# A change to a kernel

A Trainium2 kernel in raw Bass. Each change is traced through the code before it is run; then its result is given, and at the end why.

## The inputs

From the reference program:

~~~python
D_MODEL = 1024
BATCH = 1
SEQ = 512
DEPTH = 2
CHUNK = 64
N_META = 16
D_FF = 2816
N_BRANCH = 3
BRANCH_W = 512
RW_HEADS = 8
RW_HEAD = 64
RW_LORA_W = 64
RW_LORA_A = 64
RW_LORA_G = 128
RW_COLS = 3 * BRANCH_W + RW_LORA_W + RW_LORA_A + RW_LORA_G
RW_GN_EPS = 64e-5
ML_HEADS = 4
ML_HEAD = 128
ML_CONV = 4
ML_CHUNK = 64
ML_COLS = 4 * BRANCH_W + 2 * ML_HEADS
DSA_HEADS = 8
DSA_HEAD = 64
DSA_LATENT = 128
IDX_HEADS = 8
IDX_HEAD = 64
TOPK_MAX = 256
QBLOCK = 128
DSA_COLS = BRANCH_W + DSA_LATENT + IDX_HEADS * IDX_HEAD + IDX_HEAD + IDX_HEADS
GATE_COLS = N_BRANCH * D_MODEL
N_IN = RW_COLS + ML_COLS + DSA_COLS + GATE_COLS
NORM_EPS = 1e-6
kernel_name = "hybrid_rwkv7_mlstm_dsa_macaron_encoder"
_drawn_inputs = setup_inputs
def setup_inputs(seed: int = 0) -> dict:
    key = jax.random.key(seed)
    ks = iter(jax.random.split(key, 32))
    f32 = jnp.float32
    def nrm(shape, scale):
        return jax.random.normal(next(ks), shape, f32) * scale
    return {
        "x": nrm((BATCH, SEQ, D_MODEL), 1.0),
        "meta_tokens": nrm((N_META, D_MODEL), 1.0),
        "norm_gain": 1.0 + nrm((DEPTH, 6, D_MODEL), 0.02),
        "ffn_w_in": nrm((DEPTH, 2, D_MODEL, 2 * D_FF), D_MODEL ** -0.5),
        "ffn_w_out": nrm((DEPTH, 2, D_FF, D_MODEL), D_FF ** -0.5),
        "w_in": nrm((DEPTH, D_MODEL, N_IN), D_MODEL ** -0.5),
        "rw_mu": jax.random.uniform(next(ks), (DEPTH, RW_COLS), f32),
        "rw_w0": jnp.linspace(-6.5, -1.5, BRANCH_W, dtype=f32) + nrm((DEPTH, BRANCH_W), 0.1),
        "rw_w_up": nrm((DEPTH, RW_LORA_W, BRANCH_W), RW_LORA_W ** -0.5),
        "rw_a0": nrm((DEPTH, BRANCH_W), 0.1),
        "rw_a_up": nrm((DEPTH, RW_LORA_A, BRANCH_W), RW_LORA_A ** -0.5),
        "rw_g_up": nrm((DEPTH, RW_LORA_G, BRANCH_W), RW_LORA_G ** -0.5),
        "rw_k_k": 0.85 + nrm((DEPTH, BRANCH_W), 0.02),
        "rw_k_a": 1.0 + nrm((DEPTH, BRANCH_W), 0.02),
        "rw_r_k": nrm((DEPTH, RW_HEADS, RW_HEAD), 0.1),
        "rw_gn_gain": 1.0 + nrm((DEPTH, BRANCH_W), 0.02),
        "rw_gn_bias": nrm((DEPTH, BRANCH_W), 0.02),
        "ml_conv_w": nrm((DEPTH, ML_CONV, 2 * BRANCH_W), ML_CONV ** -0.5),
        "ml_conv_b": nrm((DEPTH, 2 * BRANCH_W), 0.02),
        "ml_i_bias": nrm((DEPTH, ML_HEADS), 0.1),
        "ml_f_bias": jnp.linspace(3.0, 6.0, ML_HEADS, dtype=f32) + nrm((DEPTH, ML_HEADS), 0.1),
        "ml_norm_gain": 1.0 + nrm((DEPTH, BRANCH_W), 0.02),
        "dsa_kv_norm": 1.0 + nrm((DEPTH, DSA_LATENT), 0.02),
        "dsa_w_uk": nrm((DEPTH, DSA_HEADS, DSA_HEAD, DSA_LATENT), DSA_HEAD ** -0.5),
        "dsa_w_uv": nrm((DEPTH, DSA_HEADS, DSA_LATENT, DSA_HEAD), DSA_LATENT ** -0.5),
        "w_branch": nrm((DEPTH, N_BRANCH, BRANCH_W, D_MODEL), BRANCH_W ** -0.5),
        "w_out": nrm((DEPTH, D_MODEL, D_MODEL), D_MODEL ** -0.5),
    }
def setup_inputs(seed=0):
    import zlib
    import numpy as np
    out = dict(_drawn_inputs(seed))
    spreads = {}
    factors = {'rw_k_k': 3.073,
     'rw_gn_gain': 2.938,
     'ml_conv_b': 2.812,
     'ml_i_bias': 64.0,
     'ml_norm_gain': 2.836,
     'dsa_kv_norm': 3.766}
    for name, (base, spread) in spreads.items():
        noise = np.random.default_rng([zlib.crc32(name.encode()), seed]).standard_normal(out[name].shape)
        drawn = base * np.exp(spread * noise) if base else spread * noise
        out[name] = __import__('jax').numpy.asarray(drawn.astype(out[name].dtype))
    for name, factor in factors.items():
        out[name] = (out[name] * factor).astype(out[name].dtype)
    return out
~~~

## The kernel

This version passes the check below. Parts that the changes do not touch are left out, as marked.

~~~python
import math
from contextlib import ExitStack
import numpy as np
import concourse.bass as bass
from concourse import mybir
F32 = mybir.dt.float32
F32R = mybir.dt.float32r
ALU = mybir.AluOpType
ACT = mybir.ActivationFunctionType
AX = mybir.AxisListType.X
ds = bass.ds
P = 128
D_MODEL, SEQ, N_META, DEPTH, D_FF = 1024, 512, 16, 2, 2816
T = SEQ + N_META
H2 = T // 2
KD = D_MODEL // P
# ... lines 17 to 23 left out
N_IN = C_GATE + 3 * D_MODEL
EPS = 1e-6
# ... lines 26 to 33 left out
G_NORM, G_CONVW, G_CONVB, G_MU, G_W0, G_A0, G_KK, G_KA, G_RK, G_GG, G_GB, G_MLN, G_KVN = (
    0, 48, 80, 88, 102, 106, 110, 114, 118, 122, 126, 130, 134)
G_END = 135
T_R, T_K, T_V, T_WA, T_G = 0, 4, 8, 12, 13
T_MQ, T_MK, T_MV, T_MO = 14, 18, 22, 26
# ... lines 39 to 44 stand in the diff
    def __init__(self, t0):
        self.t0 = t0
        self.a, self.n = (2, H2) if t0 == 0 else (1, T - t0)
# ... lines 48 to 52 left out
class Chain:
    def __init__(self, eng, s):
        self.eng, self.s, self.n, self.base = eng, s, 0, 0
    def __call__(self, ins):
        self.n += 1
        ins.then_inc(self.s, 1)
# ... lines 59 to 66 left out
def build_program(nc, x, meta_tokens, norm_gain, ffn_w_in, ffn_w_out, w_in, rw_mu, rw_w0, rw_w_up,
# ... lines 68 to 71 left out
    with ctx:
# ... lines 73 to 77 left out
        def S(name):
            if name not in named:
                if len(named) == len(signals):
                    signals.append(sem(f"signal{len(signals)}"))
                named[name] = signals[len(named)]
            return named[name]
        def sb(stack, name, shape, dt=F32, side="left"):
            names[name] = names.get(name, 0) + 1
            return stack.enter_context(nc.sbuf_tensor(f"{name}_{names[name]}", shape, dt, side=side))
        PS = ctx.enter_context(nc.psum_tensor("PS", [P, 8, 512], F32))
        h = sb(ctx, "h", [P, KD, T])
        fo = sb(ctx, "fo", [P, KD, T])
        uh = sb(ctx, "u_high", [P, KD, T], F32R)
        ul = sb(ctx, "u_low", [P, KD, T], F32R)
        ssq = nc.alloc_sbuf_tensor_at("ssq", [P, 3, T], F32, offset=nc.sbuf_base - 3 * T * 4)
        ident = sb(ctx, "ident", [P, P])
        ones = sb(ctx, "ones", [P, P])
# ... lines 95 to 101 left out
        dve_own, act_own, pool_own, pe_own = sem("dve_own"), sem("act_own"), sem("pool_own"), sem("pe_own")
# ... lines 103 to 109 left out
        def exact(dst, wh, wl, xh, xl, first, final):
            nc.tensor.matmul(dst, wh, xh, start=first, stop=False)
# ... lines 112 to 121 left out
        def token_sums(src, weights, nw):
            for m in range(4):
                for j, (t0, n) in enumerate(ST_):
                    c = 4 * nw * j + nw * m
                    last = nc.tensor.matmul(PS[0:n, 0, c:c + nw], src(m)[:, t0:t0 + n], weights, start=True, stop=True)
            return last
        def token_sums_out(rq, nw, a, b, op0, op1):
            c = 4 * nw * (len(ST_) - 1)
            n = ST_[-1][1]
            nc.vector.tensor_scalar(rq[:, 0:c], PS[:, 0, 0:c], a, b, op0, op1)
            return nc.vector.tensor_scalar(rq[0:n, c:c + 4 * nw], PS[0:n, 0, c:c + 4 * nw], a, b, op0, op1)
        def token_spread(lhs, m):
# ... lines 134 to 139 stand in the diff
            return ap.rearrange("p (a n) -> p a n", a=2)
        class Params:
            def __init__(self, st):
                self.pa = sb(st, "pa", [P, P])
                self.pb = sb(st, "pb", [P, P])
            def load(self, sp, l):
# ... lines 146 to 152 left out
                for src in (rw_mu, rw_w0, rw_a0, rw_k_k, rw_k_a, None, rw_gn_gain, rw_gn_bias,
                            ml_norm_gain, dsa_kv_norm):
                    if src is None:
# ... lines 156 to 159 left out
                    n = src.shape[-1] // P
                    sp.dma_start(pb[at:at + n, :], src[ds(l, 1)].rearrange("a (k p) -> (a k) p", p=P)
# ... lines 162 to 164 left out
            def turn(self, pe, bank):
                pe.wait_ge(S("params_come"), 13 * 16)
                nc.tensor.transpose(bank[:, 0:G_MU], self.pa[0:G_MU, :], ident[0:G_MU, 0:G_MU])
                n = G_END - G_MU
                nc.tensor.transpose(bank[:, G_MU:G_END], self.pb[0:n, :], ident[0:n, 0:n]
                                    ).then_inc(S("params_turned"), 1)
            def out(self, v, bank):
                v.wait_ge(S("params_turned"), 1)
                nc.vector.tensor_copy(prm[:], bank[:, 0:G_END]).then_inc(S("params"), 1)
        def phase_start(st):
            xt = sb(st, "xt", [P, 5, D_MODEL])
            firstp = Params(st)
            with nc.Block() as block:
# ... lines 178 to 184 left out
                def _(g):
                    own = Chain(g, pool_own)
                    own(g.memset(ident[:], 0.0))
# ... lines 188 to 194 stand in the diff
                        own(g.tensor_copy(eye2[b:b + 64, :], ident[b:b + 64, b:b + 64]))
                    own(g.memset(pairmask[:], 1.0))
                    for b in (0, 64):
# ... lines 198 to 205 left out
                    for kind, (value, step, base) in enumerate(
# ... lines 207 to 216 left out
                def _(pe):
                    pe.wait_ge(S("ident"), 1)
                    for j, (t0, n) in enumerate(QT):
                        pe.wait_ge(S(f"tokens_come{j}"), 16)
                        for q in range(2):
                            if j >= 4:
                                pe.wait_ge(S("h_out"), 2 * (j - 4) + q + 1)
                            for f in range(4):
                                c = (4 * q + f) * P
                                last = nc.tensor.transpose(PS[:, 2 * (j % 4) + q, f * P:f * P + n],
                                                           xt[0:n, j, c:c + P], ident[0:n, 0:n])
# ... lines 228 to 233 stand in the diff
                    nc.vector.memset(ssq[:], 0.0).then_inc(dve_own, 1)
                    for j, (t0, n) in enumerate(QT):
                        for q in range(2):
                            v.wait_ge(S("turned"), 2 * j + q + 1)
                            nc.vector.tensor_copy(h[:, 4 * q:4 * q + 4, t0:t0 + n], PS[:, 2 * (j % 4) + q].rearrange(
                                "p (f n) -> p f n", n=P)[:, :, 0:n]).then_inc(S("h_out"), 1)
                    firstp.out(v, PS[:, 2])
        class Lead:
            def __init__(self, st, ring, pre, banks, later):
# ... lines 243 to 249 stand in the diff
                return prm[:, self.pre + k:self.pre + k + 1]
            def root(self, act, x):
                act.wait_ge(S("recip"), x + 1)
                nc.scalar.activation(self.rq[:, x], self.rq[:, x], ACT.Sqrt).then_inc(S("rsqrt"), 1)
            def scalar(self, act, between=None):
                nc.scalar.activation(self.rq[:, 0], ones[:, 0:8], ACT.Sqrt).then_inc(S("table"), 1)
# ... lines 256 to 260 left out
                for k in range(KD):
                    act.wait_ge(S("h_new"), k + 1)
                    if self.later:
                        nc.scalar.activation(uh[:, k], h[:, k], ACT.Copy, scale=self.gain(k)).then_inc(S("u_high"), 1)
                    if k >= 2:
                        act.wait_ge(S("h_summed"), k - 1)
                    nc.scalar.activation(self.ring[k % 2], h[:, k], ACT.Square).then_inc(S("squares"), 1)
# ... lines 268 to 272 left out
                else:
                    self.root(act, 1)
                    for k in range(KD):
                        act.wait_ge(S("normed"), k + 1)
# ... lines 277 to 287 stand in the diff
                    last = nc.tensor.matmul(self.spread[:, t0:t0 + n],
                                            self.rq[0:n, x, j:j + 1].broadcast_to([n, P]), ident[0:n, 0:n],
                                            start=True, stop=True)
                last.then_inc(S("spread"), 1)
            def occupy(self, pe, count):
# ... lines 293 to 307 stand in the diff
                    last = nc.tensor.matmul(self.wide_sums[:, a], ones[:], self.ring[k % 2][:, a * H2:(a + 1) * H2],
                                            start=k == 0, stop=k == KD - 1)
                last.then_inc(S("h_summed"), 1)
            def factor(self, v, own, x):
# ... lines 312 to 319 stand in the diff
                own = Chain(v, S("norm_own"))
                v.wait_ge(S("table"), 1)
                own(nc.vector.memset(self.rq[:], 1.0))
                v.wait_ge(S("summed"), 1)
                self.factor(v, own, 0)
                v.wait_ge(S("spread"), 1)
                def low(k):
                    v.wait_ge(S("u_high"), k + 1)
                    nc.vector.scalar_tensor_tensor(out=ul[:, k], in0=h[:, k], scalar=self.gain(k),
                                                   in1=uh[:, k].bitcast(F32), op0=ALU.mult, op1=ALU.subtract
# ... lines 330 to 338 stand in the diff
                    low(KD - 1)
                v.wait_ge(S("h_summed"), KD)
                if self.later:
                    own(nc.vector.tensor_scalar(halves(rs[:]), self.wide_sums, 1.0 / D_MODEL, EPS, ALU.mult, ALU.add))
# ... lines 343 to 347 left out
                def subtract(k):
                    v.wait_ge(S("u_high"), k + 1)
                    nc.vector.tensor_tensor(ul[:, k], self.ring[k % 4], uh[:, k].bitcast(F32), ALU.subtract
                                            ).then_inc(S("u_low"), 1)
                for k in range(KD):
                    if k >= 4:
                        v.wait_ge(S("u_low"), k - 3)
                    nc.vector.scalar_tensor_tensor(out=self.ring[k % 4], in0=h[:, k], scalar=self.gain(k),
# ... lines 356 to 360 left out
        def phase_post_norm(st):
            lead = Lead(st, None, None, (4, 6, 0), False)
            with nc.Block() as block:
                @block.scalar
                def _(act):
                    lead.scalar(act)
                @block.tensor
                def _(pe):
                    lead.tensor_post(pe)
                @block.vector
                def _(v):
                    lead.vector(v)
        class Out:
# ... lines 374 to 379 left out
            def put(self, act, m, ready):
# ... lines 381 to 385 left out
                if m >= 2:
                    act.wait_ge(S("added"), max(1, m - 2))
                nc.scalar.activation(cut.of(ssq[:, m % 2]), ps, ACT.Square).then_inc(S("out_squares"), 1)
                nc.scalar.activation(cut.of(fo[:, m]), ps, ACT.Copy, scale=self.gs[:, m:m + 1]
                                     ).then_inc(S("out_put"), 1)
            def add(self, v):
                for m in range(1, KD - 1):
                    v.wait_ge(S("out_squares"), m + 1)
                    if m == 1 and self.cut.t0:
                        nc.vector.memset(ssq[:, 1:3, 0:self.cut.t0], 0.0)
                    if m > 1:
                        v.wait_ge(S("added"), m - 1)
                    t = slice(self.cut.t0, T)
                    nc.vector.tensor_tensor(ssq[:, 2, t], ssq[:, 2, t] if m > 1 else ssq[:, 0, t], ssq[:, m % 2, t],
                                            ALU.add).then_inc(S("added"), 1)
        def phase_ffn(hh, hl, l, which, pre, gain, cut):
            with ExitStack() as st:
# ... lines 403 to 412 left out
                first = [(t, k0) for k0 in (0, 4) for t in range(2)] + [(t, k0) for t in (2, 3) for k0 in (0, 4)]
                out = Out(st, gain, 0.5, S("unit_done"), cut)
                lead = Lead(st, [hid[:, 0], hid[:, 1]], pre, (4, 6, 0), True)
                nextp = Params(st) if which and l + 1 < DEPTH else None
                with nc.Block() as block:
                    @block.sync
                    def _(sp):
                        def load(n, r, src):
                            sp.wait_ge(S("split"), n + 1)
                            sp.sem_inc(S("asked"), 1)
                            sp.dma_start(W[:, r, 0:src.shape[1]], src).then_inc(landed[r], 16)
                        sp.sem_inc(S("split"), R)
                        for n, (t, k0) in enumerate(first):
                            load(n, n % R, wi[:, k0:k0 + 4, t // 2 * P + t % 2 * D_FF:t // 2 * P + t % 2 * D_FF + P])
                        if nextp:
                            nextp.load(sp, l + 1)
# ... lines 429 to 449 left out
                    def _(pe):
# ... lines 451 to 464 left out
                        lead.tensor_post(pe)
                        for k in range(KD):
# ... lines 467 to 472 left out
                            lead.tensor_square(pe, k)
# ... lines 474 to 480 left out
                        for u in range(NOUT):
                            m, (k0, nk) = u // len(PARTS), PARTS[u % len(PARTS)]
                            pe.wait_ge(S("split"), NIN + u + 1 + R)
                            if k0 == 0:
                                if m < 4:
                                    pe.wait_ge(dve_evac, 2 * KF + m + 1)
                                else:
                                    pe.wait_ge(S("out_put"), m - 3)
# ... lines 489 to 493 left out
                                    last = exact(PS[:, 2 * (m % 4) + a, 0:cut.n], WH[:, u % R, k - k0], WL[:, u % R, k - k0],
                                                 hh[:, k, half], hl[:, k, half], k == 0, k == KF - 1)
                            last.then_inc(S("unit_done"), 1)
# ... lines 497 to 505 stand in the diff
                            act.wait_ge(landed[r], 16 * turn + 16)
                            act.wait_ge(S("unit_done"), n + 1)
                            act.sem_inc(S("act_passed"), 1)
                            nc.scalar.activation(WH[:, r, 0:nk], W[:, r, 0:nk], ACT.Copy).then_inc(S("high"), 1)
                        def silu(i, j):
# ... lines 511 to 517 stand in the diff
                        silu(0, 0)
                        with act.Fori(1, NI) as i:
                            for s in range(4):
                                for q in range(2):
# ... lines 522 to 535 left out
                    def _(v):
                        lead.vector(v)
# ... lines 538 to 563 left out
                        out.add(v)
                        if nextp:
                            v.wait_ge(S("gs"), 1)
                            nextp.out(v, PS[:, 0])
# ... lines 568 to 571 left out
        def phase_merge(gates, vg, y_of, mh, ml, ring, l, gain, cut, st):
            R = 4
            W, WH, WL = ring
# ... lines 575 to 590 left out
            at_unit = {u: i for i, u in enumerate(units)}
# ... lines 592 to 596 left out
            with nc.Block() as block:
                @block.sync
                def _(sp):
                    for u, (kind, s, m, k0) in enumerate(units):
# ... lines 601 to 604 left out
                        src = (wb[:, 4 * s:4 * s + 4, m * P:(m + 1) * P] if kind == "b" else
                               wo[:, k0:k0 + 4, m * P:(m + 1) * P] if kind == "o" else
                               wv[:, k0:k0 + 4, C_GATE + s * D_MODEL + m * P:C_GATE + s * D_MODEL + (m + 1) * P])
                        sp.dma_start(W[:, u % R], src).then_inc(landed[u % R], 16)
# ... lines 609 to 650 left out
                def _(pe):
                    for u, (kind, s, m, k0) in enumerate(units):
# ... lines 653 to 663 left out
                        else:
                            if k0 == 0:
# ... lines 666 to 669 left out
                                else:
                                    pe.wait_ge(S("out_put"), m - 3)
                            dst, x, high_, low_, nk = PS[:, 2 * (m % 4):2 * (m % 4) + cut.a, 0:cut.n], k0, mh, ml, KD
                        for j in range(4):
# ... lines 674 to 676 left out
                                pe.wait_ge(S("mixture"), k0 + j + 1)
                            for a in range(cut.a):
                                half = cut.span(a)
# ... lines 680 to 687 stand in the diff
                    own = Chain(v, dve_own)
                    tt = nc.vector.tensor_tensor
                    def y_low(s):
# ... lines 691 to 699 left out
                    for s in (1, 2):
                        y_low(s)
                        for m in range(KD):
# ... lines 703 to 713 left out
                            own(tt(x, x, part[:, q % 2, cut.t0:T], ALU.add))
# ... lines 715 to 717 left out
                    out.add(v)
        def phase_end(st):
            ot = sb(st, "ot", [P, 4, D_MODEL])
# ... lines 721 to 745 left out
        def phase_rwkv(pj, pj_dsa, tok, y_of, l, st):
            s1, s2, s3, s4 = (sb(st, f"rw_s{i}", [P, 4, T]) for i in range(4))
            gup = sb(st, "gup", [P, BW])
            rq = sb(st, "rw_rq", [P, 8 * len(ST_)])
            early = st.enter_context(ExitStack())
            lora = sb(early, "lora", [P, BW])
            th = sb(early, "th", [P, T])
            omka = sb(early, "omka", [P, 4])
            wide = sb(early, "wide", [P, 4, len(ST_), P])
            def widen(wide, name):
                for m in range(4):
                    nc.vector.tensor_copy(
                        wide[:, m].rearrange("p j (b n) -> p j b n", b=2),
                        rq[:].rearrange("p (j c) -> p j c", c=8)[:, :, 2 * m:2 * m + 2].unsqueeze(3)
                        .broadcast_to([P, len(ST_), 2, 64])).then_inc(S(name), 1)
# ... lines 761 to 769 left out
            def chunked(t):
                return t.rearrange("p a n -> p (a n)").rearrange("p (c a t) -> p c a t", a=4, t=CH)
            c_c, b_c, p_c, v_c, bt_c, ct_c = (chunked(t) for t in (s4[:], k_, a_, kh, s1[:], s3[:]))
# ... lines 773 to 779 stand in the diff
            columns = [((0, P * t, P),) for t in ORDER] + [((0, C_DSA + P * t, P),) for t in range(9)] + [
                ((0, C_KIDX, 72), (72, C_IG, 8))]
            dense = Dense(early, w_in[ds(l, 1)].rearrange("a (k p) n -> p (a k) n", p=P), columns, None, (4, 6, 2, 0) + (4, 6) * 10,
# ... lines 783 to 785 left out
            with nc.Block() as block:
                @block.sync
                def _(sp):
                    for u in range(dense.RING):
                        dense.load(sp, u)
                    for dst, src in ((lora[0:64], rw_w_up), (lora[64:P], rw_a_up), (gup[:], rw_g_up)):
                        sp.dma_start(dst, src[ds(l, 1)].rearrange("a k n -> (a k) n")).then_inc(loaded, 16)
# ... lines 793 to 805 left out
                def _(v):
                    own = Chain(v, dve_own)
                    nc.vector.tensor_scalar(omm[:], prm[:, G_MU:G_MU + 14], -1.0, 1.0, ALU.mult, ALU.add
                                            ).then_inc(S("omm"), 1)
                    own(nc.vector.tensor_scalar(omka[:], prm[:, G_KA:G_KA + 4], -1.0, 1.0, ALU.mult, ALU.add))
                    lead.vector(v)
                    own(nc.vector.memset(rq[:], 1.0))
                    v.wait_ge(S("rs"), 1)
                    def scaled(i):
# ... lines 815 to 822 left out
                        bank = dense.bank[i]
                        nc.vector.tensor_tensor(halves(dst), PS[0:n, bank:bank + 2, 0:H2], halves(rs[0:n]), ALU.mult
                                                ).then_inc(S("d_out"), 1)
                    def mix(i):
# ... lines 827 to 829 left out
                        own(nc.vector.scalar_tensor_tensor(
                            out=pj[:, t, 1:T], in0=raw[:, i % RAW, 0:T - 1], scalar=col(G_MU, t), in1=pj[:, t, 1:T],
                            op0=ALU.mult, op1=ALU.add))
# ... lines 833 to 842 left out
                    own(nc.vector.tensor_tensor_scan(fl(s2[:]), fl(s3[:]), fl(s1[:]), 0.0, ALU.mult, ALU.add))
# ... lines 844 to 847 left out
                    own(token_sums_out(rq, 2, 1e-24, 0.0, ALU.max, ALU.add))
                    nc.vector.reciprocal(rq[:], rq[:]).then_inc(S("kappa_recip"), 1)
# ... lines 850 to 858 left out
                    for m in range(4):
                        own(nc.vector.tensor_scalar(s4[:, m], a_[:, m], col(G_KA, m), omka[:, m:m + 1],
                                                    ALU.mult, ALU.add))
                    own(nc.vector.tensor_tensor(k_, k_, s4[:], ALU.mult))
# ... lines 863 to 884 left out
                def _(act):
# ... lines 886 to 891 left out
                    def decay(dst, src, scale):
                        nc.scalar.activation(dst, src, ACT.Exp, scale=scale).then_inc(S("decays"), 1)
# ... lines 894 to 908 left out
                    lead.scalar(act, first_high)
# ... lines 910 to 933 left out
                    nc.scalar.activation(s4[:], kh, ACT.Square).then_inc(S("kappa_squares"), 1)
# ... lines 935 to 945 left out
                    nc.scalar.activation(rq[:], rq[:], ACT.Sqrt).then_inc(S("kappa_rsqrt"), 1)
# ... lines 947 to 954 left out
                def _(pe):
# ... lines 956 to 963 left out
                    def spread_out(m):
# ... lines 965 to 967 left out
                        for j, (t0, n) in enumerate(ST_):
# ... lines 969 to 973 left out
                    lead.tensor_post(pe)
                    dense.leading_pair(pe, S("u_low"), lead.tensor_square)
# ... lines 976 to 989 left out
                    token_sums(lambda m: s4[:, m], per_parity, 2).then_inc(S("kappa_sums"), 1)
# ... lines 991 to 997 left out
                    for j, (t0, n) in enumerate(QT):
# ... lines 999 to 1002 left out
            early.close()
# ... lines 1004 to 1029 left out
            with nc.Block() as block:
                @block.vector
                def _(v):
                    own = Chain(v, dve_own)
                    tt = nc.vector.tensor_tensor
                    def add_inputs(p, c):
# ... lines 1036 to 1038 left out
                        tt(state[:], sps, nn[:, c], ALU.add).then_inc(S("state"), 1)
                    nc.vector.memset(state[:], 0.0).then_inc(S("state"), 1)
                    for g in range(NG):
# ... lines 1042 to 1049 left out
                        own(tt(za[:], sg[:, s, :, 0], eye2[:].unsqueeze(1).broadcast_to([P, GC, 64]), ALU.add))
# ... lines 1051 to 1057 left out
                        own(tt(zb[:], zps, za[:], ALU.add))
# ... lines 1059 to 1062 left out
                        tt(za[:], zps, zb[:], ALU.add).then_inc(S("powers"), 1)
                        v.wait_ge(S("last_factor"), g + 1)
                        tt(zb[:], zps, za[:], ALU.add).then_inc(S("inverse"), 1)
# ... lines 1066 to 1074 left out
                        for c in range(GC):
                            tt(qp[:, c].rearrange("p (a t) -> p a t", a=4), zps[:, c].rearrange("p (a t) -> p a t", a=4),
                               tokens(r_, g, c), ALU.add)
                        v.wait_ge(S("decayed"), GC * (g + 1))
                        own(tt(mm[:].rearrange("p c a n -> p c (a n)"), mm[:].rearrange("p c a n -> p c (a n)"),
                               PS[:, 0:GC, 0:256], ALU.add))
# ... lines 1081 to 1084 left out
                def _(act):
                    copy = lambda dst, src: nc.scalar.activation(dst, src, ACT.Copy)
# ... lines 1087 to 1091 left out
                    for g in range(NG):
# ... lines 1093 to 1107 left out
                        if g < KD:
                            act.wait_ge(S("u_scaled"), g + 1)
                            nc.scalar.activation(normed[:], normed[:], ACT.Copy, scale=lead.gain(g)
# ... lines 1111 to 1134 left out
                def _(pe):
                    def both(dst, lhs, rhs, start=True, stop=True):
                        for sl in PAR:
                            last = nc.tensor.matmul(dst(sl), lhs(sl), rhs(sl), start=start, stop=stop,
                                                    skip_group_check=True)
# ... lines 1140 to 1155 left out
                    for g in range(NG):
# ... lines 1157 to 1170 left out
                        for c in range(GC):
                            whole = lambda t, sl: t[sl, GC * g + c].rearrange("p a t -> p (a t)")
                            for k, src in enumerate((p_c, v_c, bt_c, ct_c)):
                                last = both(lambda sl: tps[sl, c, k], lambda sl: whole(src, sl), lambda sl: eye2[sl])
# ... lines 1175 to 1232 left out
            with nc.Block() as block:
# ... lines 1234 to 1237 left out
                def _(v):
                    own = Chain(v, dve_own)
# ... lines 1240 to 1252 left out
                    def joined(m):
                        v.wait_ge(S("scaled"), m + 1)
                        v.wait_ge(S("bonus_out"), m + 1)
                        stt(out=y[:, m], in0=y[:, m], scalar=col(G_GG, m), in1=s1[:, m], op0=ALU.mult, op1=ALU.add
                            ).then_inc(S("joined"), 1)
                    def gated(m):
                        v.wait_ge(S("joined"), m + 1)
                        v.wait_ge(S("gates"), m + 1)
                        stt(out=halves(y[:, m]), in0=halves(y[:, m]), scalar=col(G_GB, m), in1=pair(G_PAIR[m]),
                            op0=ALU.add, op1=ALU.mult).then_inc(S("gated"), 1)
                    bonus_terms(0)
                    for m in range(4):
                        v.wait_ge(S("sum_y"), m + 1)
                        stt(out=halves(y[:, m]), in0=pair(m), scalar=-1.0 / 64, in1=halves(y[:, m]),
                            op0=ALU.mult, op1=ALU.add).then_inc(S("centred"), 1)
# ... lines 1268 to 1271 left out
                    own(token_sums_out(rq, 2, 1.0 / 64, GN_EPS, ALU.mult, ALU.add))
                    nc.vector.reciprocal(rq[:], rq[:]).then_inc(S("var_recip"), 1)
# ... lines 1274 to 1285 left out
                def _(act):
# ... lines 1287 to 1290 left out
                    nc.scalar.activation(rq[:], rq[:], ACT.Sqrt).then_inc(S("var_rsqrt"), 1)
                @block.tensor
                def _(pe):
                    def sums(src, weights, q, name):
                        for a in range(2):
                            last = nc.tensor.matmul(pair(q)[:, a], weights, src[:, a * H2:(a + 1) * H2],
                                                    start=True, stop=True)
                        last.then_inc(S(name), 1)
                    def squares(m):
                        pe.wait_ge(S("y_squares"), m + 1)
                        for j, (t0, n) in enumerate(ST_):
# ... lines 1302 to 1305 left out
                    def bonus(m):
                        pe.wait_ge(S("bonus_terms"), m + 1)
                        sums(s2[:, m], half_ones[:], B_PAIR[m], "bonus")
                    def spread_out(m):
                        for j, (t0, n) in enumerate(ST_):
                            for b in range(2):
                                c = 8 * j + 2 * m + b
                                last = nc.tensor.matmul(spread(S_PAIR[m])[64 * b:64 * b + 64, t0:t0 + n],
                                                        rq[0:n, c:c + 1].broadcast_to([n, 64]), ident[0:n, 0:n],
                                                        start=True, stop=True)
                        last.then_inc(S("var_spread"), 1)
                    def gates(m):
                        sums(pj[:, T_G], gup[:, m * P:(m + 1) * P], G_PAIR[m], "gates")
                    for m in range(4):
                        sums(y[:, m], half_ones[:], m, "sum_y")
# ... lines 1321 to 1340 left out
        class Dense:
            UK = 4
            def __init__(self, st, wv, columns, put, banks, pair=False, ring=None, ahead=(), cut=WHOLE, size=3):
                self.RING = size
                if ring:
                    self.W, self.WH, self.WL = ring
# ... lines 1347 to 1354 left out
                self.bank = [banks[t % len(banks)] for t in range(self.tiles)]
                self.freed = [max([x + 1 for x in range(t) if self.bank[x] == self.bank[t]], default=0)
# ... lines 1357 to 1398 left out
            def product(self, u, j):
                r, (t, k0) = u % self.RING, self.order[u]
                k = k0 + j
                bank = self.bank[t]
                m = sum(n for _, _, n in self.columns[t])
                for a in range(self.cut.a):
                    half = self.cut.span(a)
                    last = exact(PS[0:m, bank + a, 0:self.cut.n], self.WH[:, r, j, 0:m], self.WL[:, r, j, 0:m],
# ... lines 1407 to 1429 left out
            def after(self, act, given, whole=True, upto=None):
                while whole and KD * (self.emptied + 1) <= given:
                    t = self.emptied
                    act.wait_ge(S("d_unit"), self.per * (t + 1))
                    bank = self.bank[t]
                    self.put(act, t, PS[:, bank:bank + self.cut.a, 0:self.cut.n]).then_inc(S("d_out"), 1)
# ... lines 1436 to 1439 left out
        def phase_dsa(pj, tok, of_ml, y_of, l, st):
# ... lines 1441 to 1457 left out
            NQ = len(QT)
# ... lines 1459 to 1476 left out
            with nc.Block() as block:
# ... lines 1478 to 1487 left out
                def _(pe):
                    def index(j, hd):
                        t0, n = QT[j + 1]
# ... lines 1491 to 1499 left out
                    def logits(j, hd):
                        t0, n = QT[j]
# ... lines 1502 to 1510 left out
                    def turn(j, hd):
                        n = QT[j][1]
# ... lines 1513 to 1516 left out
                        for m in list(range(1, j + 1)) + [0]:
                            if m == 0 and j == NQ - 1:
                                pe.wait_ge(S("y"), e // 2)
                            k0, kn = QT[m]
# ... lines 1521 to 1523 left out
                    def values(j, a):
                        n = QT[j][1]
# ... lines 1526 to 1529 left out
                        for m in range(j + 1):
                            k0, kn = QT[m]
                            for b in range(2):
                                hd = 2 * a + b
                                last = nc.tensor.matmul(PS[64 * b:64 * b + 64, 5, 0:n], vh[0:kn, m, 64 * hd:64 * hd + 64],
                                                        pt[0:kn, b, m, 0:n], start=m == 0, stop=m == j,
                                                        skip_group_check=True)
                        last.then_inc(S("value_made"), 1)
                    pe.wait_ge(S("ckv_squares"), 1)
                    for a in range(2):
                        last = nc.tensor.matmul(PS[:, a, 0:H2], ones[:], sq[:, a * H2:(a + 1) * H2],
# ... lines 1541 to 1555 left out
                    for j, (t0, n) in enumerate(QT):
# ... lines 1557 to 1562 left out
                    for j, (t0, n) in enumerate(QT):
# ... lines 1564 to 1583 left out
                def _(act):
                    def relus(j, hd):
                        s, q = j * H + hd, hd % 2
                        n1, nk1 = QT[j + 1][1], sum(QT[j + 1])
# ... lines 1588 to 1592 left out
                    def exponentials(j, hd):
                        n, nk = QT[j][1], sum(QT[j])
# ... lines 1595 to 1599 left out
                    def probabilities(j, hd):
                        n, nk = QT[j][1], sum(QT[j])
# ... lines 1602 to 1606 left out
                    def turned_out(j, hd):
                        n = QT[j][1]
# ... lines 1609 to 1618 left out
                    def values_out(j, a):
                        t0, n = QT[j]
# ... lines 1621 to 1633 left out
                    for j, (t0, n) in enumerate(QT):
# ... lines 1635 to 1663 left out
                def _(v):
                    own = Chain(v, dve_own)
                    assert TOPK == 16 * H
                    def scores(j):
                        n, nk = QT[j][1], sum(QT[j])
                        for hd in range(H):
# ... lines 1670 to 1674 left out
                            else:
                                own(nc.vector.scalar_tensor_tensor(
                                    out=score[0:n, 0:nk], in0=relu[0:n, q, 0:nk], scalar=wi[0:n, j, hd:hd + 1],
                                    in1=score[0:n, 0:nk], op0=ALU.mult, op1=ALU.add))
# ... lines 1679 to 1740 left out
        def phase_mlstm(pj, vg, tok, gates, y_of, ring, l, cut, st):
            H = 4
            MQ, MK, MO = 0, 4, 8
            NS = len(ST_)
# ... lines 1745 to 1759 left out
            rq = sb(st, "ml_rq", [P, 4 * len(ST_)])
# ... lines 1761 to 1774 left out
            OUT_FIRST, OUT_REST = PS[:, 3, 0:P], (PS[:, 4], PS[:, 5])
            SCORE_BANK = (0, 2, 0, 1, 2)
            sums = lambda hd: OUT_REST[hd % 2][:, 0:4 * NS]
# ... lines 1778 to 1789 left out
            with nc.Block() as block:
                @block.sync
                def _(sp):
                    for c, src in enumerate((ml_i_bias, ml_f_bias)):
                        sp.dma_start(ibf[:, c:c + 1], src[ds(l, 1)].rearrange("a h -> h a")).then_inc(loaded, 16)
# ... lines 1795 to 1797 left out
                def _(pe):
# ... lines 1799 to 1809 left out
                    def values(e):
# ... lines 1811 to 1821 left out
                        last.then_inc(S("summed"), 1)
                    def column_sums(dst, src, hd, name):
                        for j, (t0, n) in enumerate(ST_):
                            last = nc.tensor.matmul(dst[0:n, 4 * j + hd:4 * j + hd + 1], src[:, t0:t0 + n],
                                                    ones[:, 0:1], start=True, stop=True, skip_group_check=True)
                        last.then_inc(S(name), 1)
# ... lines 1828 to 1833 left out
                    def occupy(count):
                        for _ in range(count):
                            nc.tensor.matmul(PS[:, 6, 0:P], ones[:], ones[:], start=True, stop=True,
                                             skip_group_check=True)
# ... lines 1838 to 1919 left out
                def _(v):
# ... lines 1921 to 2019 left out
                    for e, (hd, i) in enumerate(steps):
# ... lines 2021 to 2025 left out
                        if e >= 2:
                            v.wait_ge(S("summed"), e - 1)
# ... lines 2028 to 2051 left out
                def _(act):
# ... lines 2053 to 2084 left out
                    def first_out(hd):
                        act.wait_ge(S("summed"), NS * hd + 1)
                        nc.scalar.activation(hy[:, hd, 0:P], OUT_FIRST, ACT.Copy).then_inc(S("first_out"), 1)
                    def sums_out(hd):
                        act.wait_ge(S("summed"), NS * (hd + 1))
# ... lines 2090 to 2124 left out
        for l in range(DEPTH):
# ... lines 2126 to 2132 left out
            with ExitStack() as outer:
# ... lines 2134 to 2137 left out
                with ExitStack() as late:
# ... lines 2139 to 2153 left out
                    ring = tuple(sb(outer, n, [P, 4, 4, P], dt)
# ... lines 2155 to 2185 left out
~~~

## The check

Each version is built for the chip and then run in the instruction-level simulator with its race detector on. The run must end, and the outputs must be finite and agree with the reference within bounds. A version can fail by a data race, a semaphore race, a deadlock, NaN or inf, wrong values, a read of memory that it has not written, or a refusal by the build. The simulator fills memory that was never written with NaN and refuses most reads of bytes that still belong to an earlier tile.

## Change 1, to the kernel above

~~~diff
--- before.py
+++ after.py
@@ -39,6 +39,7 @@
 T_DQ, T_CKV, T_QI = 30, 34, 35
 NPROJ = 39
 EARLY = 4
+POST_BANK = 4
 QT = [(0, N_META)] + [(N_META + P * j, P) for j in range(SEQ // P)]
 ST_ = [(s, min(P, T - s)) for s in range(0, T, P)]
 class Cut:
@@ -134,6 +135,15 @@
             for j, (t0, n) in enumerate(ST_):
                 last = nc.tensor.matmul(spread(m)[:, t0:t0 + n], lhs(j)[0:n], ident[0:n, 0:n], start=True, stop=True)
             return last
+        def token_square_sums(bank, src, first, last):
+            for j, (t0, n) in enumerate(ST_):
+                ins = nc.tensor.matmul(PS[0:n, bank, 64 * j:64 * j + 64], src[:, t0:t0 + n], ones[:, 0:64],
+                                       start=first and j == 0, stop=last, skip_group_check=True)
+            return ins
+        def early_sums(pe):
+            pe.wait_ge(S("out_put"), KD - 1)
+            pe.wait_ge(S("added"), KD - 2)
+            token_square_sums(POST_BANK, ssq[:, 2], True, False)
         def spread(m):
             return PS[:, 2 * m:2 * m + 2].rearrange("p a n -> p (a n)")[:, 0:T]
         def halves(ap):
@@ -188,7 +198,7 @@
                     own(g.affine_select(out=ident[:], in_=ident[:], compare_op=ALU.not_equal, fill=1.0,
                                         base=0, pattern=[[-1, P]], channel_multiplier=1))
                     g.sem_inc(S("ident"), 1)
-                    g.memset(ones[:], 1.0)
+                    g.memset(ones[:], 1.0).then_inc(S("ones_set"), 1)
                     own(g.memset(half_ones[:], 0.0))
                     for b in (0, 64):
                         own(g.memset(half_ones[b:b + 64, b:b + 64], 1.0))
@@ -228,6 +238,10 @@
                             last.then_inc(S("turned"), 1)
                     pe.wait_ge(S("h_out"), 4)
                     firstp.turn(pe, PS[:, 2])
+                    pe.wait_ge(dve_own, 2)
+                    pe.wait_ge(S("ones_set"), 1)
+                    pe.wait_ge(S("h_out"), 2 * len(QT))
+                    token_square_sums(POST_BANK, ssq[:, 2], True, False)
                 @block.vector
                 def _(v):
                     nc.vector.memset(fo[:], 0.0).then_inc(dve_own, 1)
@@ -243,7 +257,7 @@
                 self.ring, self.pre, self.later = ring, pre, later
                 self.rq = sb(st, "rq", [P, 2, 8])
                 self.idle = PS[:, banks[2], 0:P]
-                self.sums = PS[:, banks[0]]
+                self.bank = banks[0]
                 self.wide_sums = PS[:, banks[0]:banks[0] + 2, 0:H2]
                 self.spread = PS[:, banks[1]:banks[1] + 2].rearrange("p a n -> p (a n)")[:, 0:T]
             def gain(self, k):
@@ -277,11 +291,6 @@
                         nc.scalar.activation(uh[:, k], self.ring[k % 4], ACT.Copy).then_inc(S("u_high"), 1)
                         if between:
                             between(act, k)
-            def column_sums(self, src, first, last):
-                for j, (t0, n) in enumerate(ST_):
-                    ins = nc.tensor.matmul(self.sums[0:n, 64 * j:64 * j + 64], src[:, t0:t0 + n], ones[:, 0:64],
-                                           start=first and j == 0, stop=last, skip_group_check=True)
-                return ins
             def spread_out(self, pe, x):
                 pe.wait_ge(S("rsqrt"), x + 1)
                 for j, (t0, n) in enumerate(ST_):
@@ -293,15 +302,14 @@
                 for _ in range(count):
                     nc.tensor.matmul(self.idle, ones[:], ones[:], start=True, stop=True)
             def tensor_post(self, pe):
-                self.column_sums(ssq[:, 2], True, False)
-                self.column_sums(ssq[:, 1], False, True).then_inc(S("summed"), 1)
+                token_square_sums(POST_BANK, ssq[:, 1], False, True).then_inc(S("summed"), 1)
                 self.occupy(pe, 4)
                 self.spread_out(pe, 0)
                 self.occupy(pe, 12 if self.later else 8 if self.pre is not None else 0)
             def tensor_square(self, pe, k):
                 pe.wait_ge(S("squares"), k + 1)
                 if not self.later:
-                    self.column_sums(self.ring[k % 2], k == 0, k == KD - 1).then_inc(S("h_summed"), 1)
+                    token_square_sums(self.bank, self.ring[k % 2], k == 0, k == KD - 1).then_inc(S("h_summed"), 1)
                     self.occupy(pe, 1 if k < KD - 1 else 4)
                     return
                 for a in range(2):
@@ -312,8 +320,9 @@
                 full = len(ST_) - 1
                 m = ST_[full][1]
                 rq = self.rq[:, x]
-                nc.vector.tensor_scalar(rq[:, 0:full], self.sums[:, 0:64 * full:64], 1.0 / D_MODEL, EPS, ALU.mult, ALU.add)
-                own(nc.vector.tensor_scalar(rq[0:m, full:full + 1], self.sums[0:m, 64 * full:64 * full + 1], 1.0 / D_MODEL,
+                sums = PS[:, self.bank if x else POST_BANK]
+                nc.vector.tensor_scalar(rq[:, 0:full], sums[:, 0:64 * full:64], 1.0 / D_MODEL, EPS, ALU.mult, ALU.add)
+                own(nc.vector.tensor_scalar(rq[0:m, full:full + 1], sums[0:m, 64 * full:64 * full + 1], 1.0 / D_MODEL,
                                             EPS, ALU.mult, ALU.add))
                 nc.vector.reciprocal(rq, rq).then_inc(S("recip"), 1)
             def vector(self, v):
@@ -330,9 +339,9 @@
                                                    ).then_inc(S("u_low"), 1)
                 for k in range(KD):
                     own(nc.vector.tensor_tensor(fo[:, k], fo[:, k], self.spread, ALU.mult))
-                    nc.vector.tensor_tensor(h[:, k], h[:, k], fo[:, k], ALU.add).then_inc(S("h_new"), 1)
                     if self.later and k:
                         low(k - 1)
+                    nc.vector.tensor_tensor(h[:, k], h[:, k], fo[:, k], ALU.add).then_inc(S("h_new"), 1)
                 if self.pre is None:
                     return
                 if self.later:
@@ -497,9 +506,9 @@
                         if nextp:
                             pe.wait_ge(S("out_put"), KD - 3)
                             nextp.turn(pe, PS[:, 0])
-                        else:
-                            pe.wait_ge(S("out_put"), KD - 3)
-                            lead.occupy(pe, 7)
+                        early_sums(pe)
+                        if not nextp:
+                            lead.occupy(pe, 5)
                     @block.scalar
                     def _(act):
                         def high(n, turn, r, nk):
@@ -511,7 +520,7 @@
                             act.wait_ge(S("gate_out"), 2 * i + j + 1)
                             nc.scalar.activation(sg[:, j, cut.t0:T], sg[:, j, cut.t0:T], ACT.Silu).then_inc(act_evac, 1)
                         def first_high(act, k):
-                            for n in {None: (0, 1), 0: (2,), 1: (3,), 5: (4,), 6: (5,), 7: (6,)}.get(k, ()):
+                            for n in {None: (0, 1, 2, 3), 5: (4,), 6: (5,), 7: (6,)}.get(k, ()):
                                 high(n, n // R, n % R, 4)
                         lead.scalar(act, first_high)
                         high(7, 1, 3, 4)
@@ -680,8 +689,8 @@
                                 last = exact(dst[:, a], WH[:, u % R, j], WL[:, u % R, j], high_[:, x + j, half],
                                              low_[:, x + j, half], x + j == 0, x + j == nk - 1)
                         last.then_inc(done, 1)
-                    pe.wait_ge(S("out_put"), KD - 3)
-                    for _ in range(7):
+                    early_sums(pe)
+                    for _ in range(5):
                         nc.tensor.matmul(PS[:, 0, 0:P], ones[:], ones[:], start=True, stop=True)
                 @block.vector
                 def _(v):
@@ -773,7 +782,7 @@
             omm = sb(early, "omm", [P, 14])
             raw = fo[:, 0:4]
             RAW = 4
-            lead = Lead(early, [s4[:, 0], s4[:, 1]], G_NORM + 2 * KD, (0, 2, 4), True)
+            lead = Lead(early, [s4[:, 0], s4[:, 1]], G_NORM + 2 * KD, (0, 2, 6), True)
             ORDER = (T_WA,) + tuple(range(T_K, T_K + 4)) + (T_G,) + tuple(range(T_R, T_R + 4)) + tuple(
                 range(T_V, T_V + 4))
             nrw = len(ORDER)
~~~

### Trace

1. The diff, hunk by hunk.
 - Constants: `POST_BANK = 4`.
 - New `token_square_sums(bank, src, first, last)` and `early_sums(pe)`: bank 4, `ssq[:, 2]`, semaphores `out_put` and `added`.
 - Start phase, Pool: `memset(ones)` increments a new signal `ones_set`.
 - Start phase, PE: waits `dve_own` 2, `ones_set` 1, `h_out` 10, then sums `ssq[:, 2]` into bank 4.
 - Lead: `self.sums` becomes `self.bank`; `column_sums` goes.
 - `tensor_post`: only `ssq[:, 1]`, with no start, into bank 4. `factor` reads bank 4 for x=0.
 - `Lead.vector`: `low(k - 1)` moves in front of the `h_new` add.
 - FFN tail and merge tail: `early_sums`, then 5 idle matmuls instead of 7.
 - `first_high`: units 0 to 3 all at `None`.
 - RWKV lead: idle bank 4 becomes 6.

2. Is the partial sum complete when `early_sums` reads it? `add` runs m = 1..6, one `added` each. m=1 writes `ssq[:, 2]` = slot 0 + slot 1; m=2 adds slot 0; m=6 adds slot 0 and makes `added` 6 = KD-2. `ssq[:, 2]` then holds units 0 to 6. Unit 7 squares into slot 7 % 2 = 1, which `tensor_post` adds. Nothing writes slot 2 afterwards. Put 7 writes slot 1 after `added` 5, the add that read slot 1 for m=5. The terms are complete, each counted once.

3. With a cut, `memset(ssq[:, 1:3, 0:t0])` carries no increment. Does PE see it? It stands before the first `added` instruction in the VectorE queue, which the Trainium skill's PSUM page calls strict FIFO. Later VectorE adds waited on `added` 1 and up, and `added` 6 stands behind all of them. The matmul over all T columns therefore reads zeros in 0:t0 and sums elsewhere.

4. Is bank 4 free at that point? Output m uses banks 2*(m%4)+a: m=4 gives 0,1; m=5 gives 2,3; m=6 gives 4,5; m=7 gives 6,7. `wait_ge(S("out_put"), KD - 1)` = 7 means put 6 finished its Copy, and its Square stood before that on ScalarE; `added` 6 also follows `out_squares` 7. Put 7 may still read banks 6,7, not 4. The idle matmuls and `nextp.turn` use bank 0, whose reader m=4 is covered by 5 or 7. `nextp.out` reads bank 0 on VectorE while PE writes bank 4, a different bank. For a one-half cut, m=6 is still bank 4.

5. Written bits. j=0 has n=128 and `start=first and j == 0`, so the bits of bank 4 are cleared in all four quadrants. j=1..4 write columns 64..319 with bits clear, so they overwrite; j=4 has n=16. The next phase's `ssq[:, 1]` pass has `start=False` on the same columns, bits set, so it adds. What lies between? In the FFN and merge tails only bank 0 matmuls are printed after it. In the next phase, the lines before `lead.tensor_post(pe)` are left out (451 to 464, 956 to 973); no printed line writes bank 4 there.

6. Does each `tensor_post` have a feeder? Leads are printed in FFN, RWKV and post-norm. Start, FFN and merge tails feed them. The calling order in lines 2126 to 2185 is left out; the natural chain start, FFN 0, RWKV, ..., merge, FFN 1, next FFN 0 or post-norm has one feeder before each lead. DSA and mLSTM stand between RWKV's lead and merge, where bank 4 carries no post-norm sum.

7. Start phase. Token transposes use banks 2*(j%4)+q; j=2 uses 4,5. `h_out` rises 2 per j over five tiles, 10 in all, so the wait for 10 covers all copies out of bank 4. `fo` and `ssq` memsets each add 1 to `dve_own`; 2 needs both, and no other increment of it is printed there. `ones` is written by Pool with `ones_set`. All VectorE copies need only transposes already issued, so no cycle. The turn of parameters writes bank 2, read by VectorE, apart from bank 4. ssq=0 gives 0, then EPS: finite.

8. Next reader of bank 4. `summed` is followed by `factor`, reading `PS[:, POST_BANK]`. Meanwhile PE runs `occupy(pe, 4)`: FFN idle bank 0, RWKV idle now bank 6. No bank-4 collision. `spread_out` waits `rsqrt` 1, which follows `recip`, which follows `own` of both reads. So every later PE write to bank 4 (FFN `wide_sums`, RWKV dense tile 0) is ordered after the read.

9. Idle bank 6 in RWKV against dense tile 1 in bank 6: for this lead `occupy` is called only in `tensor_post`, before `leading_pair`; the `later` branch of `tensor_square` has no occupy. RWKV spread is banks 2,3 and `wide_sums` 0,1. FFN spread is 6,7, idle 0. Nothing overlaps. x=1 in `factor` needs `later` false with `pre` set, which no printed Lead has; it would still use its own bank.

10. Moved `h_new`. k=0: multiply, add, `h_new` 1. k=1: multiply, `low(0)` waits `u_high` 1, which needs `h_new` 1, already given; then `h_new` 2. k=7: `low(6)` waits `u_high` 7, given from `h_new` 7; then `h_new` 8 and `low(7)`. Could h_new(k+1) coming later close a cycle? Its printed waiter is ScalarE iteration k, while `low(k-1)` needs only iteration k-1, earlier in that queue. No new cycle arises. `low(k-1)` reads `h[:, k-1]`, seen complete through `u_high`; the add reads `fo[:, k]` after the chained multiply.

11. `first_high`. `high(n)` waits `landed[r]` and `unit_done` n+1. Old `high(3)` ran at k=1, before unit 0 (which needs k=3) could finish, so 4 increments are preset; whose line presets them is left out. Old `high(0)` at `None` already needed the first of them. If the preset were in pieces, 3 and 4 might come late, but nothing printed suggests it. SP issues loads 0 to 3 on `split` preset R=4, so the DMAs land. Units 4, 5, 6 keep their places: `high(4)` at k=5 needs unit 0, whose k=3 term needs `low(3)`, issued at VectorE k=4. That is reachable.

12. Names and legality. `column_sums` in mLSTM is a separate function. A hidden use of `lead.sums` cannot be excluded; none is printed. The operands are the old ones, fp32 stationary `ssq` and `ones[:, 0:64]`, output 64 columns of one bank. No SBUF is added, and one signal name is new in a small phase. The open group carries `skip_group_check=True`.

13. Weighing. The riskiest new access is the early write of bank 4, held open across a phase boundary. `wait_ge(S("out_put"), KD - 1)` with `added` 6 closes its start, the `rsqrt` wait closes its end, and moving the RWKV idle bank to 6 removes the clash. The remaining doubt sits in left-out lines: the preset and the start of each PE block. No printed line gives a fault, so the expected result is a pass.

Verdict before the run: it passes the check (chance of passing: 87 in 100).

### Result

The version passed the check.

## Why change 1 passed

A near version failed with a data race:

~~~text
PsumBankConflict: PSUM bank conflict (core 0): DVE READ(PS) and the earlier PE WRITE(PS) both use PSUM bank 4, partitions 0-31, and nothing orders them: the earlier instruction is PE instruction #3276 and engine DVE is only synchronized with PE instructions through #3272.
Prior Instruction I-3621 :  PE Matmult out=[dt.float32@PS_set+2048:[[4096, 128], [1, 128]]] in=[dt.float32@ones_1_set:[[128, 128], [1, 128]], dt.float32@ones_1_set:[[128, 128], [1, 128]]] start_tensor_calc=True stop_tensor_calc=True tile_size=(128, 128) tile_position=(0, 0) 
[cut]
~~~

From that version to this one:

~~~diff
--- before.py
+++ after.py
@@ -783,5 +783,5 @@
             raw = fo[:, 0:4]
             RAW = 4
-            lead = Lead(early, [s4[:, 0], s4[:, 1]], G_NORM + 2 * KD, (0, 2, 4), True)
+            lead = Lead(early, [s4[:, 0], s4[:, 1]], G_NORM + 2 * KD, (0, 2, 6), True)
             ORDER = (T_WA,) + tuple(range(T_K, T_K + 4)) + (T_G,) + tuple(range(T_R, T_R + 4)) + tuple(
                 range(T_V, T_V + 4))
~~~

The riskiest place is bank 4 just after `summed`. `tensor_post` ends the post-norm sums in `POST_BANK` with `.then_inc(S("summed"), 1)`, then runs `self.occupy(pe, 4)`. VectorE waits for `summed` and reads `PS[:, self.bank if x else POST_BANK]`, with x=0. Nothing orders those four idle matmuls against that read, so they need another bank. RWKV's `Lead` has banks `(0, 2, 6)`: spread in 2 and 3, idle in 6, sums in 4. The FFN and post-norm leads idle in bank 0.

The near version kept `(0, 2, 4)`. Its message shows the pair: a PE matmul of `ones` by `ones`, 128 columns at offset 2048 of 4096, which is bank 4, against a DVE read of that bank. DVE was synchronized through PE #3272, and #3276 is four later. That fits the fourth idle matmul after `summed`. Before the change this lead read its sums from bank 0, so idling in bank 4 was harmless.

The rule is on the Trainium skill's PSUM page: guard by bank and quadrant, since two engines there at once collide. The message agrees.

Later PE writes to bank 4 come after `spread_out`, which waits for `rsqrt`; that follows `recip`, issued after both reads.

On a chip. No chip run of this version is shown, and a pass in the simulator leaves that open.

The trace in hindsight. The forecast was right. Steps 8 and 9 decided it: the idle matmuls between `summed` and the `rsqrt` wait now use bank 6, and bank 6 is not yet in use by dense tiles. Step 13 names the move as the one that "removes the clash", which the near run confirms. Steps 5, 6 and 11 rested on left-out lines: the start of the PE blocks, the order of the phases, and the preset of `unit_done`. The pass settles, for the simulator, that nothing spoils the open bank-4 sum and that the earlier `high` calls do not deadlock.

To carry over. When a result moves to a fixed PSUM bank, list the banks of filler matmuls issued between the producer's increment and the reader's release, for every instance of the shared class.
